# A change to a kernel

A Trainium2 kernel in raw Bass. Each change is traced through the code before it is run; then its result is given, and at the end why.

## The inputs

From the reference program:

~~~python
D_MODEL = 1024
BATCH = 1
SEQ = 1024
DEPTH = 1
CHUNK = 64
Q_BLOCK = 128
PLE_DIM = 256
D_FF = 4 * D_MODEL
EPS = 1e-6
GLA_HEADS = 4
GLA_DK = D_MODEL // 16
GLA_DV = D_MODEL // 8
GLA_GATE_RANK = 16
GLA_TAU = 16.0
GLA_WIDTH = GLA_HEADS * GLA_DV
MLA_HEADS = 8
MLA_NOPE = 64
MLA_ROPE = 32
MLA_V = 64
MLA_QK = MLA_NOPE + MLA_ROPE
MLA_Q_RANK = 256
MLA_KV_RANK = 128
MLA_WIDTH = MLA_HEADS * MLA_V
ROPE_THETA = 10000.0
D_MIX = GLA_WIDTH + MLA_WIDTH
IN_SPLITS = (GLA_HEADS * GLA_DK, GLA_HEADS * GLA_DK, GLA_WIDTH, GLA_GATE_RANK,
             GLA_WIDTH, MLA_Q_RANK, MLA_KV_RANK, MLA_ROPE)
D_IN = (GLA_HEADS * GLA_DK * 2 + GLA_WIDTH * 2 + GLA_GATE_RANK
        + MLA_Q_RANK + MLA_KV_RANK + MLA_ROPE)
CTX_LEN = 256
GRID_W = 64
N_MIXERS = 3
N_ATTN = (DEPTH + 2) // N_MIXERS
N_FNET = (DEPTH + 1) // N_MIXERS
N_RWKV = DEPTH // N_MIXERS
NORM_EPS = 1e-6
DA_HEADS = 8
DA_HEAD_DIM = D_MODEL // DA_HEADS // 2
ROPE_BASE = 10000.0
SUBLN_EPS = 1e-5
FN_GROUPS = 8
def setup_inputs(seed=0):
    out = dict(first_inputs(seed))
    for name, value in second_inputs(seed + 1).items():
        if name != "x":
            out[name + "_2"] = value
    return out
def setup_inputs(seed=0):
    import zlib
    import numpy as np
    out = dict(_drawn_inputs(seed))
    spreads = {}
    factors = {'gla_gate_b': 3.049,
     'mla_q_norm': 7.237,
     'mla_kv_norm': 3.843,
     'qk_norm_q': 6.832,
     'qk_norm_k': 6.745,
     'ple_norm': 4.795,
     'b_ple_gate': 4.874,
     'ctx_2': 8.0,
     'c_ctx_2': 7.507,
     'norm_gain_2': 8.0,
     'ada_b_2': 8.0,
     'final_gain_2': 7.722,
     'da_lam_q_2': 8.0,
     'da_lam_k_2': 8.0,
     'da_subln_gain_2': 22.15}
    for name, (base, spread) in spreads.items():
        noise = np.random.default_rng([zlib.crc32(name.encode()), seed]).standard_normal(out[name].shape)
        drawn = base * np.exp(spread * noise) if base else spread * noise
        out[name] = jnp.asarray(drawn.astype(out[name].dtype))
    for name, factor in factors.items():
        out[name] = (out[name] * factor).astype(out[name].dtype)
    return out
~~~

## The kernel

This version passes the check below. Parts that the changes do not touch are left out, as marked.

~~~python
from contextlib import ExitStack
import concourse.bass as bass
from concourse import mybir
F32 = mybir.dt.float32
F32R = mybir.dt.float32r
I32 = mybir.dt.int32
ALU = mybir.AluOpType
ACT = mybir.ActivationFunctionType
AX = mybir.AxisListType
P = 128
S = 1024
D = 1024
TT = S // P
KT = D // P
NCOL = 512
HALVES = S // NCOL
CTX = 256
CT = CTX // P
EPS = 1e-6
GH, GDK, GDV, GR = 4, 64, 128, 16
MH, MNOPE, MROPE, MV, MQK = 8, 64, 32, 64, 96
MQR, MKVR = 256, 128
DH, DD = 8, 64
D_FF = 4096
LAMBDA_INIT = 0.2
SLOTS = 4
RING = 4
class Tiles:
    def __init__(self):
        self.halves = [None, None]
    def __getitem__(self, at):
        rows, k, cols = at
        half, i = divmod(k, KT // 2)
        return self.halves[half][rows, i, cols]
class Chip:
    def __init__(self, nc, ctx):
        self.nc, self.ctx = nc, ctx
        self.used = []
        self.Xhi, self.Xlo = Tiles(), Tiles()
        self.out_stored = nc.alloc_semaphore("out_stored")
    def sb(self, name, shape, dt=F32, ctx=None):
        return (ctx or self.ctx).enter_context(self.nc.sbuf_tensor(name, shape, dt))
    def hold_x(self, name, ctx, halves=(0, 1)):
# ... lines 44 to 49 stand in the diff
        s = self.nc.alloc_semaphore(name)
        self.used.append(s)
        return s
    def renew_semaphores(self):
        nc, used = self.nc, self.used
        with nc.Block() as block:
            @block.gpsimd
            def _(pool):
                numbers = sorted(s.num for s in used)
                at = 0
                for i in range(1, len(numbers) + 1):
                    if i == len(numbers) or numbers[i] != numbers[i - 1] + 1:
                        nc.gpsimd.sem_clear(range(numbers[at], numbers[i - 1] + 1))
                        at = i
        for s in used:
            nc.release_semaphore(s)
        self.used = []
def constants(nc, chip, a):
# ... lines 68 to 75 left out
    with ExitStack() as ctx:
# ... lines 77 to 91 left out
class Weights:
    def __init__(self, chip, name, ctx, groups, done=None):
# ... lines 94 to 96 left out
        self.hi = c.sb(f"{name}_w_hi", [P, 2, KT, NCOL], F32R, ctx=ctx)
        self.lo = c.sb(f"{name}_w_lo", [P, 2, KT, NCOL], F32R, ctx=ctx)
# ... lines 99 to 104 left out
        self.first = [sum(len(x) for x in groups[:g]) for g in range(len(groups) + 1)]
# ... lines 106 to 108 left out
    def load_chunk(self, sp, n):
# ... lines 110 to 112 left out
        at = 0
        for piece in (ap if isinstance(ap, list) else [ap]):
            w = piece.shape[1]
            sp.dma_start(self.stage[:, n % SLOTS, at:at + w], piece).then_inc(self.loaded[n % SLOTS], 16)
            at += w
    def _loads(self, n):
        return sum(len(ap) if isinstance(ap, list) else 1 for m, (_, _, ap) in enumerate(self.chunks[:n + 1])
# ... lines 120 to 122 left out
        return sum(x.shape[1] for x in ap) if isinstance(ap, list) else ap.shape[1]
# ... lines 124 to 156 left out
def project_and_prepare(nc, chip, a, d):
# ... lines 158 to 178 left out
    RING = 4
# ... lines 180 to 182 left out
    with ExitStack() as ctx:
        sb = lambda n, s, dt=F32: c.sb("pp_" + n, s, dt, ctx=ctx)
        sem = lambda n: c.sem("pp_" + n, ctx)
        free = c.H[:].rearrange("p a n -> p (a n)")
        zc = free[:, 0:TT * ZW].rearrange("p (t n) -> p t n", t=TT)
        at = TT * ZW
# ... lines 189 to 195 left out
        with ExitStack() as early:
            rows = c.sb("pp_rows", [P, 4, D], ctx=early)
# ... lines 198 to 200 left out
        ring = sb("ring", [P, RING, NCOL])
# ... lines 202 to 222 left out
        v_hi, v_lo = sb("v_hi", [P, MH, MV], F32R), sb("v_lo", [P, MH, MV], F32R)
# ... lines 224 to 230 left out
        z_loaded = [sem(f"z_loaded{i}") for i in range(SLOTS)]
        w_loaded = [sem(f"w_loaded{i}") for i in range(2 * SLOTS)]
        w_hi_ready, w_lo_ready = sem("w_hi_ready"), sem("w_lo_ready")
        result_ready, copied, z_stored = sem("result_ready"), sem("copied"), sem("z_stored")
        stored = [sem(f"stored{i}") for i in range(RING)]
# ... lines 236 to 280 left out
        def _(sp):
            def load_z(k):
                r = slice(k * P, (k + 1) * P)
                if k >= SLOTS:
                    sp.wait_ge(w_lo_ready, k - SLOTS + 1)
                sp.dma_start(stage[:, k % SLOTS, 0:GR], w_in[r, g_low:g_r]).then_inc(z_loaded[k % SLOTS], 16)
                sp.dma_start(stage[:, k % SLOTS, GR:ZW], w_in[r, c_q:c_q + ZW - GR]).then_inc(z_loaded[k % SLOTS], 16)
            def load(g, k):
                sp.wait_ge(w_lo_ready, SLOTS + k // 2 + 1 if g == 1 else (g - 1) * KT + k + 1)
                sp.dma_start(piece_stage[:, k], w_in[k * P:(k + 1) * P, first_col[g]:first_col[g] + GW])\
                    .then_inc(w_loaded[k], 16)
            def load_x(t):
                if t >= 4:
                    sp.wait_ge(x_scaled, t - 3)
                sp.dma_start(rows[:, t % 4], a["x"][0, t * P:(t + 1) * P, :]).then_inc(x_loaded[t], 16)
# ... lines 296 to 310 left out
            for n, place in enumerate(u_rows):
                load_x(4 + n)
                sp.dma_start(w_f[:, n, 0:place.shape[1]], place).then_inc(u_loaded[n], 16)
# ... lines 314 to 316 left out
            def store_values(t):
                sp.wait_ge(v_lo_ready, t + 1)
                sp.dma_start(d["mv_hi"][:, t].rearrange("h p v -> p h v"), v_hi[:].bitcast(F32)).then_inc(v_out, 16)
                sp.dma_start(d["mv_lo"][:, t].rearrange("h p v -> p h v"), v_lo[:].bitcast(F32)).then_inc(v_out, 16)
# ... lines 321 to 349 left out
        def _(pool):
            def split_lo(g, k):
                raw, _, _ = staged(g, k)
                pool.wait_ge(w_hi_ready, g * KT + k + 1)
                nc.gpsimd.tensor_tensor(w_lo[:, k, columns(g)], raw, w_hi[:, k, columns(g)].bitcast(F32), ALU.subtract)\
                    .then_inc(w_lo_ready, 1)
# ... lines 356 to 406 left out
        def _(act):
            def split_hi(g, k):
                raw, arrived, count = staged(g, k)
                act.wait_ge(arrived, count)
                if g:
                    act.wait_ge(result_ready, first_out[max(g - 1, 1)])
                nc.scalar.activation(w_hi[:, k, columns(g)], raw, ACT.Copy).then_inc(w_hi_ready, 1)
            def split_up(n):
                act.wait_ge(u_loaded[n], 16)
                nc.scalar.activation(u_dst[n][0], w_f[:, n, 0:u_rows[n].shape[1]], ACT.Copy).then_inc(u_hi_ready, 1)
            def store(n):
                _, held, place = result(n)
                act.wait_ge(copied, n + 1)
                act.dma_start(place, held).then_inc(stored[n % RING], 16)
            def take(n):
                g, o = outs[n]
                act.wait_ge(result_ready, n + 1)
# ... lines 424 to 433 left out
                if n - first_out[1] >= RING:
                    act.wait_ge(stored[n % RING], 16 * stores_at(n - RING))
# ... lines 436 to 526 left out
            for i in range(RING):
                n = max(m for m in range(first_out[1], len(outs)) if m % RING == i)
                act.wait_ge(stored[i], 16 * stores_at(n))
# ... lines 530 to 688 left out
        def _(pe):
            def project(s):
# ... lines 691 to 698 left out
                for k in range(part * KT // parts, (part + 1) * KT // parts):
                    if o == 0:
                        pe.wait_ge(w_lo_ready, g * KT + k + 1)
# ... lines 702 to 713 left out
                if part == parts - 1:
                    last.then_inc(result_ready, 1)
# ... lines 716 to 777 left out
def gated_linear_attention(nc, chip, a, d):
    c = chip
    CH = 4
    UT = CH * P
    UNITS = [(h, p) for h in range(TT // CH) for p in range(GH // 2)]
# ... lines 783 to 785 left out
    CHUNKS = len(UNITS) * CH
    BLOCKS = ([(0, 0, P, 0, P)] + [(1, at, 64, 0, 64) for at in range(0, P, 64)] +
              [(NQ - 1, at, 32, 0, 32) for at in range(0, P, 32)] + [(2, at, 16, 16, 16) for at in range(0, P, 32)])
    with ExitStack() as ctx:
        sb = lambda n, s, dt=F32: c.sb("gla_" + n, s, dt, ctx=ctx)
        sem = lambda n: c.sem("gla_" + n, ctx)
# ... lines 792 to 813 left out
        on = sb("on", [P, 2, CH, 2 * GDV])
# ... lines 815 to 825 left out
        loaded, mask_loaded, v_loaded, gate_loaded = (
            sem(x) for x in ("loaded", "mask_loaded", "v_loaded", "gate_loaded"))
        qk_loaded = [sem(f"qk_loaded{i}") for i in range(2)]
# ... lines 829 to 849 left out
        def _(sp):
# ... lines 851 to 862 left out
            ):
                sp.dma_start(place, src).then_inc(s, 16)
# ... lines 865 to 886 left out
        def _(pool):
# ... lines 888 to 896 left out
            def prep(u, part):
                h, p = UNITS[u]
                kk = kT[:, p, h * UT:(h + 1) * UT]
                pool.wait_ge(qk_loaded[h], 32)
                if u >= 2 and part == 1:
                    pool.wait_ge(st_used, 2 * CH * (u - 1))
                for need, src, dst in ((), ((1, expo[:, 0], 0), (2, expo[:, 1], 1)), ((3, expo[:, 0], 2), (5, expn[:], 3)),
                                       ((7, expo[:, 1], 4),))[part]:
                    pool.wait_ge(exp_ready, 7 * u + need)
                    nc.gpsimd.tensor_tensor(ks[:, u % 2, dst], kk, src, ALU.mult).then_inc(k_used, 1)
# ... lines 907 to 919 left out
        def _(act):
            act.wait_ge(gl_turned, 1)
            nc.scalar.activation(glowT[:, 0:NCOL], banks[0][0:GR, :], ACT.Copy).then_inc(gl_ready, 1)
            nc.scalar.activation(glowT[:, NCOL:S], banks[1][0:GR, :], ACT.Copy).then_inc(gl_ready, 1)
# ... lines 924 to 965 left out
            def keys(n):
# ... lines 967 to 1007 left out
        def _(dve):
# ... lines 1009 to 1021 left out
            def prep(u, part):
# ... lines 1023 to 1025 left out
                dve.wait_ge(qk_loaded[h], 32)
                def decayed(i, need, src):
                    dve.wait_ge(exp_ready, 7 * u + need)
                    nc.vector.tensor_tensor(qs[:, par, i], qq, src, ALU.mult).then_inc(q_used, 1)
# ... lines 1030 to 1069 left out
            def advance(n):
# ... lines 1071 to 1074 left out
                for hd in range(2):
                    rows, cols = slice(64 * hd, 64 * hd + 64), slice(GDV * hd, GDV * (hd + 1))
# ... lines 1077 to 1138 left out
        def _(pe):
# ... lines 1140 to 1153 left out
            def scores(n):
# ... lines 1155 to 1165 left out
                for lv, at, n_s, ahead, n_t in BLOCKS:
                    at_s, at_t = i * P + at, i * P + at + ahead
                    for hd in range(2):
                        rows = slice(64 * hd, 64 * hd + 64)
# ... lines 1170 to 1229 left out
            pe.wait_ge(v_loaded, 16)
# ... lines 1231 to 1245 left out
def latent_attention(nc, chip, a, d):
    c = chip
    HEADS_OUT = GH * GDV // P
    QT = S // P
    PER = QT // 2
    U = MH * PER
    G = U // 2
    KB = QT + 1
    CHUNKS = 3
    BUF = 4
# ... lines 1256 to 1262 left out
        cut = (late + 1) // 2
# ... lines 1264 to 1269 left out
        for base, place, keys in ((W, 0, QT - r), (0, QT - r, r + 2)):
# ... lines 1271 to 1275 left out
    with ExitStack() as ctx:
        sb = lambda n, s, dt=F32: c.sb("ma_" + n, s, dt, ctx=ctx)
        sem = lambda n: c.sem("ma_" + n, ctx)
        q_hi, q_lo = sb("q_hi", [MQK, 2, S], F32R), sb("q_lo", [MQK + 1, 2, S], F32R)
        k_hi, k_lo = sb("k_hi", [MQK + 1, 2, S], F32R), sb("k_lo", [MQK, 2, S], F32R)
        v = sb("v", [P, 2, TT, 2, MV], F32R)
        prob = sb("prob", [P, BUF, KB * P])
        pT_hi, pT_lo = sb("pT_hi", [P, 2, KB + 1, W], F32R), sb("pT_lo", [P, 2, KB + 1, W], F32R)
        o_low, o_sum = sb("o_low", [MV, NCOL]), sb("o_sum", [P, NCOL])
        low_score, sums, inv = (sb(x, [P, U, 2]) for x in ("low_score", "sums", "inv"))
# ... lines 1286 to 1290 left out
        qk_loaded, v_loaded = [[sem(f"{x}{i}") for i in range(2)] for x in ("qk_loaded", "v_loaded")]
# ... lines 1292 to 1309 left out
        def _(sp):
            for h in range(MH):
                if h >= 2:
                    sp.wait_ge(scored, 2 * PER * (h - 1))
                for place, src in ((q_hi[:, h % 2], d["mqk_hi"][0, h]), (k_hi[0:MQK, h % 2], d["mqk_hi"][1, h]),
                                   (k_lo[:, h % 2], d["mqk_lo"][1, h]), (q_lo[0:MQK, h % 2], d["mqk_lo"][0, h])):
                    sp.dma_start(place.bitcast(F32), src).then_inc(qk_loaded[h % 2], 16)
                if h >= 2:
                    sp.wait_ge(o_ready, 2 * (h - 1))
                for place, src in ((v[:, h % 2, :, 0], d["mv_hi"][h].rearrange("t p v -> p t v")),
                                   (v[:, h % 2, :, 1], d["mv_lo"][h].rearrange("t p v -> p t v"))):
                    sp.dma_start(place.bitcast(F32), src).then_inc(v_loaded[h % 2], 16)
                if h == 1:
                    sp.dma_start(c.H[:], a["x"][0].rearrange("(t p) n -> p t n", p=P)).then_inc(x_loaded, 16)
            for i in range(2):
                for place, at in ((c.mod_bias[:, i], 0), (mod_scale[:, i], D)):
                    sp.dma_start(place, d["mod_row"][i, at:at + D].rearrange("(k p) -> p k", p=P)).then_inc(mod_loaded, 16)
# ... lines 1327 to 1354 left out
        def _(pe):
            pe.wait_ge(mask_copied, 4)
            def score(u, z):
                h = u // PER
                s = h % 2
                qt, blocks, _ = parts(u)[z]
                if u % PER == 0 and z == 0:
                    pe.wait_ge(qk_loaded[s], 64 * (h // 2 + 1))
# ... lines 1363 to 1367 left out
                keys = blocks * P
                tile = score_tile(u, z)
                for at in range(0, keys, NCOL):
                    end = min(at + NCOL, keys)
# ... lines 1372 to 1391 left out
            def values(n):
# ... lines 1393 to 1395 left out
                if half == 0:
                    pe.wait_ge(lo_ready, CHUNKS * n)
                    if g:
                        pe.wait_ge(o_sum_ready, g)
                    if 2 * g % PER == 0:
                        pe.wait_ge(v_loaded[s], 32 * (h // 2 + 1))
# ... lines 1402 to 1427 left out
        def _(act):
# ... lines 1429 to 1434 left out
            def exp(u, z):
                _, blocks, first = parts(u)[z]
                act.wait_ge(low_score_ready, 2 * u + z + 1)
                if u >= BUF:
                    act.wait_ge(turned, CHUNKS * (u - BUF + 1))
# ... lines 1440 to 1442 left out
            def high(u, i):
                m = CHUNKS * u + i
                _, blocks, place, b = chunk(u, i)
# ... lines 1446 to 1475 left out
        def _(dve):
# ... lines 1477 to 1481 left out
            def invert(u):
                dve.wait_ge(exp_ready, 2 * u + 2)
                nc.vector.reciprocal(inv[:, u], sums[:, u]).then_inc(inv_ready, 1)
            def low(u, i):
                m = CHUNKS * u + i
                _, blocks, place, b = chunk(u, i)
# ... lines 1488 to 1515 left out
def residual_to_differential(nc, chip, a, d):
# ... lines 1517 to 1529 left out
    DP_AT = PROJ2_AT + PK
# ... lines 1531 to 1534 left out
    DPG = len(GROUPS)
    CHUNKS = DP_AT + DPG * KT
# ... lines 1537 to 1545 left out
    N = len(outs)
    done_at = [sum(x[0] <= p for x in outs) for p in range(DPG)]
    first_of = [sum(x[0] < p for x in outs) for p in range(DPG)]
    ropes = [n for n in range(N) if outs[n][1] in ("q", "k")]
# ... lines 1550 to 1552 left out
    has_low = [x[1] != "z" for x in outs]
    lows_upto = [sum(has_low[:n + 1]) for n in range(N)]
# ... lines 1555 to 1560 left out
    with ExitStack() as ctx:
        sb = lambda n, s, dt=F32: c.sb("rm_" + n, s, dt, ctx=ctx)
        sem = lambda n: c.sem("rm_" + n, ctx)
# ... lines 1564 to 1570 left out
        with ExitStack() as early:
            h_hi, h_lo = (c.sb(f"rm_h_{x}", [P, FT, S], F32R, ctx=early) for x in ("hi", "lo"))
        with ExitStack() as middle:
            ple = lambda n, s, dt=F32: c.sb("rm_" + n, s, dt, ctx=middle)
            pT_hi, pT_lo = ple("pT_hi", [P, PK, S], F32R), ple("pT_lo", [P, PK, S], F32R)
            proj_hi, proj_lo = ple("proj_hi", [P, PK, NCOL], F32R), ple("proj_lo", [P, PK, NCOL], F32R)
            bias, logit = ple("bias", [P, D]), ple("logit", [P, 2, NCOL])
        ctx_hi, ctx_lo = (c.sb(f"ctx_{x}", [P, KT, CTX], F32R, ctx=ctx) for x in ("hi", "lo"))
# ... lines 1579 to 1593 left out
        w_hi_ready, w_lo_ready = sem("w_hi_ready"), sem("w_lo_ready")
# ... lines 1595 to 1603 left out
        gate_ready, proj_ready, logit_ready, sig_ready, mul_ready, ple_added, full_ready = (
            sem(x) for x in ("gate_ready", "proj_ready", "logit_ready", "sig_ready", "mul_ready", "ple_added", "full_ready"))
        ctx_loaded = [sem(f"ctx_loaded{j}") for j in range(CT)]
        dsem = lambda n: c.sem("dp_" + n, ctx)
        result_ready = dsem("result_ready")
        copied, roped, product_ready, sine_ready = dsem("copied"), dsem("roped"), dsem("product_ready"), dsem("sine_ready")
# ... lines 1610 to 1615 stand in the diff
                half, k = divmod(n, KT)
                return w_out[k * P:(k + 1) * P, half * NCOL:(half + 1) * NCOL]
            if n < GATE_AT:
                g, x = divmod(n - MLP_AT, 2 * KT)
                which, k = divmod(x, KT)
                if which == 0:
# ... lines 1622 to 1630 left out
            cols = slice(half * NCOL, (half + 1) * NCOL)
# ... lines 1632 to 1647 left out
        tok_of = lambda t: slice(t * P, (t + 1) * P)
        cols_of = lambda half: slice(half * NCOL, (half + 1) * NCOL)
# ... lines 1650 to 1655 left out
        def columns(n):
            _, kind, f, at = outs[n]
            return slice(S, S + CTX) if kind == "context" else cols_of(at)
        width = lambda n: CTX if outs[n][1] == "context" else NCOL
        def stored_before(engine, n):
            if n >= 2:
                engine.wait_ge(stored[n % 2], 16 * sum(1 + has_low[m] for m in range(n % 2, n, 2)))
# ... lines 1663 to 1668 left out
        def _(sp):
            def load(n):
                if n >= SLOTS:
                    sp.wait_ge(w_lo_ready, n - SLOTS + 1)
                sp.dma_start(stage[:, n % SLOTS], rows(n)).then_inc(loaded[n % SLOTS], 16)
# ... lines 1674 to 1702 left out
            def store(n):
                p, kind, f, at = outs[n]
                i = n % 2
                for part, t in enumerate((out_hi, out_lo)[:1 + has_low[n]]):
# ... lines 1707 to 1709 left out
                    if kind == "v":
                        held = held.rearrange("p (h n) -> p h n", h=4)
                        place = d[("dv_hi", "dv_lo")[part]][h:h + 4, :, at, :].rearrange("h p n -> p h n")
                    elif kind == "q":
                        place = d["dq"][h, part, :, columns(n)]
                    elif kind == "z":
                        place = d["dz"][h, :, columns(n)]
                    else:
                        place = d[("dk_hi", "dk_lo")[part]][h].rearrange("z p s -> (z p) s")[:, columns(n)]
                    sp.dma_start(place, held).then_inc(stored[i], 16)
            for n in range(N):
                p = outs[n][0]
                m = dp_chunk(p + 1, n - first_of[p] + 2)
                if n - first_of[p] < KT and m < CHUNKS:
# ... lines 1724 to 1728 left out
                if n == FT + KT - 1:
                    load_context(1)
                if n in rope_index:
                    if rope_index[n] in changes:
                        load_table(rope_index[n])
# ... lines 1734 to 1742 stand in the diff
                hi, lo = parts(n)
                pool.wait_ge(w_hi_ready, n + 1)
                if n >= DP_AT and sorted_columns((n - DP_AT) // KT):
                    for b in range(2):
                        last = nc.gpsimd.tensor_tensor(pair_member(lo, b, True), pair_member(stage[:, n % SLOTS], b, False),
                                                       pair_member(hi, b, True).bitcast(F32), ALU.subtract)
                    last.then_inc(w_lo_ready, 1)
                    return
                nc.gpsimd.tensor_tensor(lo, stage[:, n % SLOTS], hi.bitcast(F32), ALU.subtract).then_inc(w_lo_ready, 1)
# ... lines 1752 to 1769 left out
            def shifted_low(t):
                for b in range(2):
                    pool.wait_ge(full_ready, 2 * t + b + 1)
                    hi, lo = ((ctx_hi, ctx_lo) if t >= TT else (c.Xhi.halves[b], c.Xlo.halves[b]))
                    ks = slice(4 * b, 4 * b + 4) if t >= TT else slice(0, 4)
                    tok = tok_of(t - TT if t >= TT else t)
                    nc.gpsimd.tensor_tensor(lo[:, ks, tok], full[b].rearrange("p (k n) -> p k n", n=P),
                                            hi[:, ks, tok].bitcast(F32), ALU.subtract).then_inc(x_lo_ready[2], 1)
# ... lines 1778 to 1797 left out
            for n in range(dp_chunk(3, 0), CHUNKS):
                split_lo(n)
        @block.scalar
        def _(act):
            def split(n):
                act.wait_ge(loaded[n % SLOTS], 16 * (n // SLOTS + 1))
                hi, _ = parts(n)
# ... lines 1805 to 1807 left out
                elif p >= 2:
                    act.wait_ge(result_ready, done_at[p - 2])
                if p >= 0 and sorted_columns(p):
                    for b in range(2):
                        last = nc.scalar.activation(pair_member(hi, b, True), pair_member(stage[:, n % SLOTS], b, False),
# ... lines 1813 to 1815 left out
                nc.scalar.activation(hi, stage[:, n % SLOTS], ACT.Copy).then_inc(w_hi_ready, 1)
# ... lines 1817 to 1880 left out
            def copy(n):
                r = rope_index[n]
                act.wait_ge(result_ready, n + 1)
# ... lines 1884 to 1888 left out
            def high(n):
# ... lines 1890 to 1892 left out
                else:
                    act.wait_ge(result_ready, n + 1)
# ... lines 1895 to 1944 left out
        def _(dve):
# ... lines 1946 to 2048 left out
            def rotate(n):
                r = rope_index[n]
                i = r % 2
                dve.wait_ge(table_loaded, 32 * (1 + sum(y <= r for y in changes)))
# ... lines 2053 to 2058 left out
            def low(n):
                dve.wait_ge(hi_ready, n + 1)
                stored_before(dve, n)
                lo, hi = (t[:, n % 2, 0:width(n)] for t in (out_lo, out_hi))
# ... lines 2063 to 2065 left out
                else:
                    nc.vector.tensor_tensor(lo, source(n), hi, ALU.subtract).then_inc(lo_ready, 1)
# ... lines 2068 to 2075 left out
        def _(pe):
# ... lines 2077 to 2086 left out
            def by_tile(bank, t, slot, signal, first=None):
                product(nc, bank[:], [((c.Xhi[:, k, tok_of(t)], c.Xlo[:, k, tok_of(t)]),
                                       (w_hi[:, slot, k], w_lo[:, slot, k])) for k in range(KT)], NCOL, signal,
                        (lambda k: pe.wait_ge(w_lo_ready, first + k + 1)) if first is not None else None)
# ... lines 2091 to 2097 left out
            for g in range(G):
                for o in range(UP):
# ... lines 2100 to 2107 left out
                    product(nc, up_bank[n % 3][:],
                            [((w_hi[:, 0, k, f * P:(f + 1) * P], w_lo[:, 0, k, f * P:(f + 1) * P]),
                              (c.Xhi[:, k, cols_of(h)], c.Xlo[:, k, cols_of(h)])) for k in range(KT)], NCOL, up_ready,
                            (lambda k: pe.wait_ge(w_lo_ready, up_chunk(g, k) + 1)) if o == 0 else None)
                    if n == 0:
                        turn(0, TT - 1)
                for o in range(DOWN):
# ... lines 2115 to 2124 left out
                    product(nc, down_bank[n % 5][:],
# ... lines 2126 to 2128 left out
                            (lambda j: pe.wait_ge(w_lo_ready, down_chunk(g, HALVES * j + half) + 1)) if o < HALVES else None)
# ... lines 2130 to 2145 left out
            def project(n):
# ... lines 2147 to 2154 left out
                product(nc, proj_bank[n % 2][:],
                        [((pT_hi[:, k, tok_of(t)], pT_lo[:, k, tok_of(t)]), (proj_hi[:, k], proj_lo[:, k]))
                         for k in range(PK)], NCOL, proj_ready,
                        (lambda k: pe.wait_ge(w_lo_ready, proj_chunk(half, k) + 1)) if t == 0 else None)
# ... lines 2159 to 2172 left out
            def result(n):
                p, kind, f, at = outs[n]
                if n >= NBANK:
# ... lines 2176 to 2178 left out
                    elif has_low[m]:
# ... lines 2180 to 2196 left out
                product(nc, dp_bank[n % NBANK][:, 0:width(n)], terms, width(n), result_ready,
                        (lambda k: pe.wait_ge(w_lo_ready, dp_chunk(p, k) + 1)) if n == first_of[p] else None)
            pe.wait_ge(x_lo_ready[2], TT)
            for n in range(N):
# ... lines 2201 to 2210 left out
def differential_attention(nc, chip, a, d):
    c = chip
    K = S + CTX
    KB = K // P
    QT = S // P
    N = DH * QT
    CHUNKS = -(-KB // 4)
    BUF = 4
    PIECES = [(at, min(at + NCOL, K)) for at in range(0, K, NCOL)]
    STEPS = range(-3, N + 2)
    HALF = (range(0, KB // 2), range(KB // 2, KB))
# ... lines 2222 to 2242 stand in the diff
        inv_ready, ratio_ready, rest_scaled, prob_ready = (
            sem(x) for x in ("inv_ready", "ratio_ready", "rest_scaled", "prob_ready"))
        turned, hi_ready, lo_ready = sem("turned"), sem("hi_ready"), sem("lo_ready")
        o_ready, o_copied, o_added = sem("o_ready"), sem("o_copied"), sem("o_added")
        o_stored = [sem(f"o_stored{i}") for i in range(2)]
        block = ctx.enter_context(nc.Block())
        turn_bank = lambda i: bank_a if i == 0 else bank_b
        def bank_a_read(engine, n):
            p, half = divmod(n - 3, 2)
# ... lines 2252 to 2286 stand in the diff
        def _(pe):
            def score(n, z):
                h, qt = divmod(n, QT)
                s = h % 2
                if qt == 0:
                    if h == 0:
                        pe.wait_ge(z_loaded[z], 16 * 6)
                    elif z == 0:
                        pe.wait_ge(qk_loaded[s], 16 * 12 * ((h + 1) // 2 if s else h // 2))
                if n:
# ... lines 2297 to 2304 stand in the diff
                    pe.wait_ge(prob_ready, n + 1)
                    if n >= 3:
                        bank_a_read(pe, n)
                elif i == 2:
                    pe.wait_ge(lo_ready, CHUNKS * n + 2)
                elif n:
                    pe.wait_ge(lo_ready, CHUNKS * n)
                for j in range(4 * i, min(4 * i + 4, KB)):
                    last = nc.tensor.transpose(turn_bank(i)[:, (j % 4) * P:(j % 4 + 1) * P],
                                               prob[:, n % BUF, 0, j * P:(j + 1) * P], c.ident[:])
                last.then_inc(turned, 1)
            def values(n):
# ... lines 2317 to 2319 left out
                if half == 0:
                    if pair == 0:
                        pe.wait_ge(v_loaded[s], 32 * (h // 2 + 1))
                if n < N:
                    pe.wait_ge(lo_ready, CHUNKS * n + 1)
                else:
                    pe.wait_ge(lo_ready, CHUNKS * N)
# ... lines 2327 to 2333 stand in the diff
            for n in STEPS:
                if 0 <= n < N:
                    turn(n, 0)
                    turn(n, 1)
                if n + 3 < N:
                    score(n + 3, 0)
                if n >= 2:
                    values(n)
                if 0 <= n < N:
                    turn(n, 2)
                if n + 3 < N:
# ... lines 2345 to 2350 stand in the diff
                act.wait_ge(low_score_ready, 2 * n + z + 1)
                if n >= BUF:
                    act.wait_ge(turned, CHUNKS * (n - BUF + 1))
                nc.scalar.activation(prob[:, n % BUF, z], scores[z][:, 0:K], ACT.Exp, scale=-1.0,
                                     bias=low_score[:, n, z:z + 1], accum_out=sums[:, n, z:z + 1])\
                    .then_inc(exp_ready, 1)
            def high(n, i):
                j, e = 4 * i, min(4 * i + 4, KB)
                act.wait_ge(turned, CHUNKS * n + i + 1)
                if i == 0 and n % 2 == 0 and n >= 4:
                    act.wait_ge(o_ready, n - 2)
                nc.scalar.activation(aT_hi[:, n // 2 % 2, j:e, (n % 2) * P:(n % 2 + 1) * P],
                                     turn_bank(i)[:, 0:(e - j) * P].rearrange("p (j q) -> p j q", q=P),
                                     ACT.Copy).then_inc(hi_ready, 1)
            def out(n):
# ... lines 2366 to 2370 left out
                nc.scalar.activation(o_sb[:, m % 2, 2 * i * P:2 * (i + 1) * P], bank_a[:, 0:2 * P], ACT.Copy)\
                    .then_inc(o_copied, 1)
            for n in STEPS:
                if 0 <= n < N:
                    high(n, 0)
                    high(n, 1)
                if 0 <= n + 2 < N:
# ... lines 2378 to 2380 left out
                if 0 <= n < N:
                    high(n, 2)
                if n + 3 < N:
                    exp(n + 3, 0)
        @block.gpsimd
        def _(pool):
            for n in range(N):
                pool.wait_ge(ratio_ready, n + 1)
                p0, p1 = prob[:, n % BUF, 0], prob[:, n % BUF, 1]
                nc.gpsimd.tensor_scalar(p1, p1, ratio[:, n:n + 1], 1.0, ALU.mult, ALU.mult).then_inc(rest_scaled, 1)
# ... lines 2391 to 2393 left out
        def _(dve):
            dve.wait_ge(lam_loaded, 32)
            nc.vector.tensor_tensor(lam_prod[:], lam_in[:, 0], lam_in[:, 1], ALU.mult).then_inc(lam_step, 1)
            dve.wait_ge(lam_step, 1)
            nc.vector.tensor_reduce(out=lam_sum[:], in_=lam_prod[:], op=ALU.add, axis=AX.X).then_inc(lam_summed, 1)
# ... lines 2399 to 2403 left out
            def row_min(n, z):
                dve.wait_ge(scored, 2 * n + z + 1)
                nc.vector.tensor_reduce(out=low_score[:, n, z:z + 1], in_=scores[z][:, 0:K], op=ALU.min,
                                        axis=AX.X).then_inc(low_score_ready, 1)
            def weigh(n):
                dve.wait_ge(exp_ready, 2 * n + 2)
                nc.vector.reciprocal(inv[:, n:n + 1], sums[:, n, 1:2]).then_inc(inv_ready, 1)
                dve.wait_ge(inv_ready, n + 1)
                nc.vector.tensor_scalar(ratio[:, n:n + 1], inv[:, n:n + 1], sums[:, n, 0:1], lam[:], ALU.mult, ALU.mult)\
                    .then_inc(ratio_ready, 1)
            def low(n, i):
                j, e = 4 * i, min(4 * i + 4, KB)
                dve.wait_ge(hi_ready, CHUNKS * n + i + 1)
                q = slice((n % 2) * P, (n % 2 + 1) * P)
                nc.vector.tensor_tensor(aT_lo[:, n // 2 % 2, j:e, q],
                                        turn_bank(i)[:, 0:(e - j) * P].rearrange("p (j q) -> p j q", q=P),
                                        aT_hi[:, n // 2 % 2, j:e, q].bitcast(F32), ALU.subtract).then_inc(lo_ready, 1)
            def add(n):
# ... lines 2422 to 2426 left out
                nc.vector.tensor_tensor(o, bank_a[:, 0:2 * P], o, ALU.add).then_inc(o_added, 1)
# ... lines 2428 to 2441 left out
def head_norm_project(nc, chip, a, d, out):
# ... lines 2443 to 2448 left out
    N = HALVES * DH
    PACK = 4
    ZS = 4
    with ExitStack() as ctx:
        sb = lambda n, s, dt=F32: c.sb("hp_" + n, s, dt, ctx=ctx)
        sem = lambda n: c.sem("hp_" + n, ctx)
# ... lines 2455 to 2460 left out
        rows = sb("rows", [PACK, PACK, P])
# ... lines 2462 to 2472 left out
        z_loaded = [sem(f"z_loaded{i}") for i in range(ZS)]
# ... lines 2474 to 2476 left out
        result_ready, gated, added, norm_summed, mean_ready, rstd_ready, out_ready = (
            sem(x) for x in ("result_ready", "gated", "added", "norm_summed", "mean_ready", "rstd_ready", "out_ready"))
# ... lines 2479 to 2483 left out
        def _(sp):
# ... lines 2485 to 2488 left out
            def load_z(n):
# ... lines 2490 to 2492 left out
                sp.dma_start(z[:, n % ZS], d["dz"][h, :, half * NCOL:(half + 1) * NCOL]).then_inc(z_loaded[n % ZS], 16)
# ... lines 2494 to 2509 left out
            sp.wait_ge(y_ready, N - 2)
# ... lines 2511 to 2517 left out
        def _(pool):
# ... lines 2519 to 2521 left out
            def by_z(n):
                pool.wait_ge(scaled, n + 1)
                pool.wait_ge(z_loaded[n % ZS], 16 * (n // ZS + 1))
# ... lines 2525 to 2585 left out
        def _(pe):
# ... lines 2587 to 2611 left out
            def by_head(half, h):
# ... lines 2613 to 2615 left out
                for i in range(QT2):
# ... lines 2617 to 2622 left out
                    if h == DH - 1:
                        last.then_inc(result_ready, 1)
# ... lines 2625 to 2656 left out
        def _(dve):
# ... lines 2658 to 2660 left out
            nc.vector.tensor_copy(rows[:], c.ident[0:PACK, 0:PACK].unsqueeze(2).to_broadcast([PACK, PACK, P]))\
# ... lines 2662 to 2670 left out
            def low(n):
                half, h = divmod(n, DH)
                cols = slice(half * NCOL, (half + 1) * NCOL)
# ... lines 2674 to 2676 left out
            def add(n):
                half, g, t = outs[n]
                cols = slice(g * NCOL, (g + 1) * NCOL)
                dve.wait_ge(result_ready, n + 1)
# ... lines 2681 to 2704 left out
            low(N - 1)
# ... lines 2706 to 2715 left out
def program(nc, a, out):
    with ExitStack() as ctx:
        ctx.enter_context(nc.allow_non_contiguous_dma(reason="gains and transposed results"))
        c = Chip(nc, ctx)
        def scratch(name, shape):
            return nc.dram_tensor(name, shape, F32, kind="Internal").ap()
        d = {
            "zc": scratch("zc", [TT, P, GR]), "gqk": scratch("gqk", [4, P, S]),
            "gv": scratch("gv", [TT, P, NCOL]), "gr": scratch("gr", [TT, P, NCOL]),
            "mqk_hi": scratch("mqk_hi", [2, MH, MQK, S]), "mqk_lo": scratch("mqk_lo", [2, MH, MQK, S]),
            "mv_hi": scratch("mv_hi", [MH, TT, P, MV]), "mv_lo": scratch("mv_lo", [MH, TT, P, MV]),
            "dq": scratch("dq", [DH, 2, P, S]),
            "dk_hi": scratch("dk_hi", [DH, 2, DD, S + CTX]), "dk_lo": scratch("dk_lo", [DH, 2, DD, S + CTX]),
            "dv_hi": scratch("dv_hi", [DH, P, TT + CT, P]), "dv_lo": scratch("dv_lo", [DH, P, TT + CT, P]),
            "dz": scratch("dz", [DH, P, S]), "do": scratch("do", [DH, P, S]),
# ... lines 2731 to 2736 stand in the diff
        with ExitStack() as x_ctx:
            c.hold_x("xa", x_ctx, halves=(0,))
            gated_linear_attention(nc, c, a, d)
            c.hold_x("xb", x_ctx, halves=(1,))
            c.renew_semaphores()
# ... lines 2742 to 2748 stand in the diff
            c.hold_x("x2", x_ctx)
            head_norm_project(nc, c, a, d, out)
_INS = ["x", "p", "positions", "attn_norm", "w_in", "gla_gate_w2", "gla_gate_b", "gla_out_norm", "mla_q_norm",
        "mla_w_uq", "mla_kv_norm", "mla_w_ukv", "qk_norm_q", "qk_norm_k", "w_out", "mlp_norm", "w_mlp_up",
        "w_mlp_down", "ple_norm", "w_ple_gate", "b_ple_gate", "w_ple_proj", "c_2", "ctx_2", "c_ctx_2",
        "norm_gain_2", "ada_w_2", "ada_b_2", "final_gain_2", "da_w_in_2", "da_lam_q_2", "da_lam_k_2",
        "da_subln_gain_2", "da_w_out_2"]
def shape_constants():
    import numpy as np
    f = np.float32
    inv = (f(10000.0) ** (-np.arange(0, MROPE, 2, dtype=f) / f(MROPE))).astype(f)
    n = np.arange(S)
# ... lines 2761 to 2765 left out
    return {"inv_freq": inv[None], "da_cos": feature_rows(cos, cos), "da_sin": feature_rows(-sin, sin),
            "gla_causal": (s <= t).astype(f)}
def kernel(**inputs):
# ... lines 2769 to 2773 left out
    for name, array in [(n, inputs[n]) for n in _INS] + list(shape_constants().items()):
        array = np.ascontiguousarray(array)
        arrays[f"in_{name}"] = array
        args[name] = nc.dram_tensor(f"in_{name}", array.shape, mybir.dt.from_np(array.dtype),
                                    kind="ExternalInput").ap()
    out = nc.dram_tensor("out", (1, S, D), F32, kind="ExternalOutput").ap()
# ... lines 2780 to 2782 left out
~~~

## The check

Each version is built for the chip and then run in the instruction-level simulator with its race detector on. The run must end, and the outputs must be finite and agree with the reference within bounds. A version can fail by a data race, a semaphore race, a deadlock, NaN or inf, wrong values, a read of memory that it has not written, or a refusal by the build. The simulator fills memory that was never written with NaN and refuses most reads of bytes that still belong to an earlier tile. The race detector takes semaphore waits and drains, with what follows from them, as order. Queue order serves between TensorE's matmuls and transposes, except in the row-tile case below; on another engine it does not order a compute instruction's write after an earlier compute instruction's read, whatever the distance. It also counts as data races, when nothing orders them, two engines on one PSUM bank and 32-partition quadrant, reads included; two matmuls from different row tiles of one tiling mode into one bank and quadrant; and two Pool instructions in which different Q7 cores both read or both write the same 16 partitions, the cores being counted from each operand's start partition. A wait on an engine's compute instruction covers its earlier compute instructions. Most reads of SBUF or PSUM bytes last written under another tensor's name are refused, padding included.

## Change 1, to the kernel above

~~~diff
--- before.py
+++ after.py
@@ -44,6 +44,38 @@
         for i in halves:
             self.Xhi.halves[i] = self.sb(f"{name}_hi{i}", [P, KT // 2, S], F32R, ctx)
             self.Xlo.halves[i] = self.sb(f"{name}_lo{i}", [P, KT // 2, S], F32R, ctx)
+    def place_differential(self):
+        keys = S + CTX
+        with ExitStack() as ctx:
+            sb = lambda name, shape, dt=F32: self.sb("da_" + name, shape, dt, ctx)
+            sb("sums_place", [P, DH * TT, 2])
+            prob, aT_lo = sb("prob", [P, 4, 2, keys]), sb("aT_lo", [P, 2, keys // P, 2 * P], F32R)
+            low_score, inv, ratio = sb("low_score", [P, DH * TT, 2]), sb("inv", [P, DH * TT]), sb("ratio", [P, DH * TT])
+            lam_in, lam_prod = sb("lam_in", [P, 2, 2, DD]), sb("lam_prod", [P, 2, DD])
+            sb("space_a", [P, 256])
+            q0 = sb("q0", [P, 2, S], F32R)
+            k_hi0, v_hi0 = sb("k_hi0", [P, 2, keys], F32R), sb("v_hi0", [P, keys // P, P], F32R)
+            sb("space_b", [P, 256])
+            q1, v_hi1 = sb("q1", [P, 2, S], F32R), sb("v_hi1", [P, keys // P, P], F32R)
+            sb("space_c", [P, 768])
+            k_lo0, v_lo0 = sb("k_lo0", [P, 2, keys], F32R), sb("v_lo0", [P, keys // P, P], F32R)
+            k_hi1, k_lo1 = sb("k_hi1", [P, 2, keys], F32R), sb("k_lo1", [P, 2, keys], F32R)
+            v_lo1 = sb("v_lo1", [P, keys // P, P], F32R)
+            aT_hi = sb("aT_hi", [P, 2, keys // P, 2 * P], F32R)
+            o_sb = sb("o_sb", [P, 2, NCOL])
+        self.da = dict(prob=prob, aT_lo=aT_lo, aT_hi=aT_hi, low_score=low_score, inv=inv, ratio=ratio, lam_in=lam_in,
+                       lam_prod=lam_prod, o_sb=o_sb, q=(q0, q1), k_hi=(k_hi0, k_hi1), k_lo=(k_lo0, k_lo1),
+                       v_hi=(v_hi0, v_hi1), v_lo=(v_lo0, v_lo1))
+    def load_head(self, sp, d, h, z, signal):
+        q, k_hi, k_lo = (self.da[x][h % 2] for x in ("q", "k_hi", "k_lo"))
+        hi, lo = d["dk_hi"][h, z], d["dk_lo"][h, z]
+        rows = slice(z * DD, (z + 1) * DD)
+        for place, src in ((q[0:DD, z], d["dq"][h, 0, rows]), (q[DD:P, z], d["dq"][h, 1, rows]),
+                           (k_hi[0:DD, z], hi), (k_hi[DD:P, z], hi), (k_lo[0:DD, z], lo), (k_lo[DD:P, z], lo)):
+            sp.dma_start(place.bitcast(F32), src).then_inc(signal, 16)
+    def load_values(self, sp, d, h, signal):
+        for place, src in ((self.da["v_hi"][h % 2], d["dv_hi"][h]), (self.da["v_lo"][h % 2], d["dv_lo"][h])):
+            sp.dma_start(place[:].bitcast(F32), src).then_inc(signal, 16)
     def banks(self, name, ctx, n=8):
         return [ctx.enter_context(self.nc.psum_tensor(f"{name}{i}", [P, NCOL], F32)) for i in range(n)]
     def sem(self, name, ctx):
@@ -1610,6 +1642,7 @@
         hi_ready, lo_ready, table_loaded = dsem("hi_ready"), dsem("lo_ready"), dsem("table_loaded")
         swap_loaded = [dsem(f"swap_loaded{i}") for i in range(2)]
         stored = [dsem(f"stored{i}") for i in range(2)]
+        c.z_loaded, c.v_loaded = [[dsem(f"{x}{i}") for i in range(2)] for x in ("z_loaded", "v_loaded")]
         block = ctx.enter_context(nc.Block())
         def rows(n):
             if n < MLP_AT:
@@ -1734,9 +1767,18 @@
                     swap(n)
                 if n >= 1:
                     store(n - 1)
+                if n == done_at[-2]:
+                    sp.wait_ge(result_ready, n)
+                    sp.wait_ge(w_lo_ready, CHUNKS)
+                    for i in range(2):
+                        sp.wait_ge(stored[i], 16 * sum(1 + has_low[m] for m in range(i, n, 2)))
+                for z in range(2):
+                    if n == done_at[-2] + 1 + z:
+                        c.load_head(sp, d, 0, z, c.z_loaded[z])
+                if n == done_at[-2] + 3:
+                    c.load_values(sp, d, 0, c.v_loaded[0])
             store(N - 1)
-            for i in range(2):
-                sp.wait_ge(stored[i], 16 * sum(1 + has_low[m] for m in range(i, N, 2)))
+        c.dp_stored = [(stored[i], 16 * sum(1 + has_low[m] for m in range(i, N, 2))) for i in range(2)]
         @block.gpsimd
         def _(pool):
             def split_lo(n):
@@ -2222,21 +2264,17 @@
     with ExitStack() as ctx:
         sb = lambda n, s, dt=F32: c.sb("da_" + n, s, dt, ctx=ctx)
         sem = lambda n: c.sem("da_" + n, ctx)
-        q = sb("q", [P, 2, 2, S], F32R)
-        k_hi, k_lo = sb("k_hi", [P, 2, 2, K], F32R), sb("k_lo", [P, 2, 2, K], F32R)
-        v_hi, v_lo = sb("v_hi", [P, 2, KB, P], F32R), sb("v_lo", [P, 2, KB, P], F32R)
-        prob = sb("prob", [P, BUF, 2, K])
-        aT_hi, aT_lo = sb("aT_hi", [P, 2, KB, 2 * P], F32R), sb("aT_lo", [P, 2, KB, 2 * P], F32R)
-        low_score, inv, ratio = sb("low_score", [P, N, 2]), sb("inv", [P, N]), sb("ratio", [P, N])
+        sb("place", [P, 42880])
+        q, k_hi, k_lo, v_hi, v_lo = (c.da[x] for x in ("q", "k_hi", "k_lo", "v_hi", "v_lo"))
+        prob, aT_hi, aT_lo = (c.da[x] for x in ("prob", "aT_hi", "aT_lo"))
+        low_score, inv, ratio = (c.da[x] for x in ("low_score", "inv", "ratio"))
         sums = c.da_sums
-        lam_in, lam_prod = sb("lam_in", [P, 2, 2, DD]), sb("lam_prod", [P, 2, DD])
+        lam_in, lam_prod, o_sb = (c.da[x] for x in ("lam_in", "lam_prod", "o_sb"))
         lam_sum, lam_exp, lam = sb("lam_sum", [P, 2]), sb("lam_exp", [P, 2]), sb("lam", [P, 1])
-        o_sb = sb("o_sb", [P, 2, NCOL])
         scores = [ctx.enter_context(nc.psum_tensor(f"da_scores{i}", [P, 3 * NCOL], F32)) for i in range(2)]
         bank_a, bank_b = c.banks("da_turn", ctx, 2)
-        z_loaded = [sem(f"z_loaded{i}") for i in range(2)]
+        z_loaded, v_loaded = c.z_loaded, c.v_loaded
         qk_loaded = [sem(f"qk_loaded{i}") for i in range(2)]
-        v_loaded = [sem(f"v_loaded{i}") for i in range(2)]
         lam_loaded, lam_step, lam_summed, lam_exped = (
             sem("lam_loaded"), sem("lam_step"), sem("lam_summed"), sem("lam_exped"))
         scored, low_score_ready, exp_ready = sem("scored"), sem("low_score_ready"), sem("exp_ready")
@@ -2252,35 +2290,22 @@
             engine.wait_ge(o_added if half else o_copied, p + 1)
         @block.sync
         def _(sp):
-            def load_qk(h, z, signal):
-                s = h % 2
-                hi, lo = d["dk_hi"][h, z], d["dk_lo"][h, z]
-                rows = slice(z * DD, (z + 1) * DD)
-                for place, src in ((q[0:DD, s, z], d["dq"][h, 0, rows]), (q[DD:P, s, z], d["dq"][h, 1, rows]),
-                                   (k_hi[0:DD, s, z], hi), (k_hi[DD:P, s, z], hi),
-                                   (k_lo[0:DD, s, z], lo), (k_lo[DD:P, s, z], lo)):
-                    sp.dma_start(place.bitcast(F32), src).then_inc(signal, 16)
-            def load_v(h):
-                s = h % 2
-                for place, src in ((v_hi[:, s], d["dv_hi"][h]), (v_lo[:, s], d["dv_lo"][h])):
-                    sp.dma_start(place.bitcast(F32), src).then_inc(v_loaded[s], 16)
-            load_qk(0, 0, z_loaded[0])
-            load_qk(0, 1, z_loaded[1])
             sp.dma_start(lam_in[:, 0], a["da_lam_q_2"].to_broadcast([P, 2, DD])).then_inc(lam_loaded, 16)
             sp.dma_start(lam_in[:, 1], a["da_lam_k_2"].to_broadcast([P, 2, DD])).then_inc(lam_loaded, 16)
-            load_v(0)
-            load_qk(1, 0, qk_loaded[1])
-            load_qk(1, 1, qk_loaded[1])
-            load_v(1)
+            for signal, count in c.dp_stored:
+                sp.wait_ge(signal, count)
+            c.load_head(sp, d, 1, 0, qk_loaded[1])
+            c.load_head(sp, d, 1, 1, qk_loaded[1])
+            c.load_values(sp, d, 1, v_loaded[1])
             for m in range(N // 4):
                 h, half = divmod(m, 2)
                 sp.wait_ge(o_added, 2 * (m + 1))
                 sp.dma_start(d["do"][h, :, half * NCOL:(half + 1) * NCOL], o_sb[:, m % 2]).then_inc(o_stored[m % 2], 16)
                 if half and h + 2 < DH:
                     sp.wait_ge(scored, 2 * QT * (h + 1))
-                    load_qk(h + 2, 0, qk_loaded[h % 2])
-                    load_qk(h + 2, 1, qk_loaded[h % 2])
-                    load_v(h + 2)
+                    c.load_head(sp, d, h + 2, 0, qk_loaded[h % 2])
+                    c.load_head(sp, d, h + 2, 1, qk_loaded[h % 2])
+                    c.load_values(sp, d, h + 2, v_loaded[h % 2])
             for i in range(2):
                 sp.wait_ge(o_stored[i], 16 * (N // 8))
         @block.tensor
@@ -2297,8 +2322,8 @@
                     pe.wait_ge(exp_ready, 2 * n + z - 1)
                 for at, end in PIECES:
                     for i, k in enumerate((k_hi, k_lo)):
-                        last = nc.tensor.matmul(scores[z][:, at:end], q[:, s, z, qt * P:(qt + 1) * P],
-                                                k[:, s, z, at:end], start=(i == 0), stop=(i == 1))
+                        last = nc.tensor.matmul(scores[z][:, at:end], q[s][:, z, qt * P:(qt + 1) * P],
+                                                k[s][:, z, at:end], start=(i == 0), stop=(i == 1))
                 last.then_inc(scored, 1)
             def turn(n, i):
                 if i == 0:
@@ -2327,7 +2352,7 @@
                     bank_a_read(pe, n)
                 for j in HALF[half]:
                     for x, y in ((v_hi, aT_hi), (v_hi, aT_lo), (v_lo, aT_hi)):
-                        last = nc.tensor.matmul(bank_a[:, 0:2 * P], x[:, s, j], y[:, p % 2, j],
+                        last = nc.tensor.matmul(bank_a[:, 0:2 * P], x[s][:, j], y[:, p % 2, j],
                                                 start=(j == HALF[half][0] and x is v_hi and y is aT_hi),
                                                 stop=(j == HALF[half][-1] and x is v_lo))
                 last.then_inc(o_ready, 1)
@@ -2345,6 +2370,8 @@
                     score(n + 3, 1)
         @block.scalar
         def _(act):
+            for signal, count in c.dp_stored:
+                act.wait_ge(signal, count)
             act.wait_ge(lam_summed, 1)
             nc.scalar.activation(lam_exp[:], lam_sum[:], ACT.Exp).then_inc(lam_exped, 1)
             def exp(n, z):
@@ -2731,6 +2758,7 @@
             "mod_row": scratch("mod_row", [2, 3 * D]),
         }
         constants(nc, c, a)
+        c.place_differential()
         with ExitStack() as x_ctx:
             c.hold_x("x1", x_ctx)
             project_and_prepare(nc, c, a, d)
@@ -2742,7 +2770,6 @@
             latent_attention(nc, c, a, d)
             c.renew_semaphores()
             residual_to_differential(nc, c, a, d)
-        c.renew_semaphores()
         c.da_sums = c.sb("da_sums", [P, DH * TT, 2])
         differential_attention(nc, c, a, d)
         with ExitStack() as x_ctx:
~~~

### Trace

1. The hunks, in order.
 - `place_differential` allocates the differential tensors of `self.da` in a stack that closes at once. `load_head` and `load_values` are the shared loaders.
 - Residual block: new semaphores `c.z_loaded` and `c.v_loaded`. The SP loop gains waits and the head 0 loads near `done_at[-2]`. The final waits on `stored` go, and `c.dp_stored` carries their counts.
 - Differential: one `place` of 42880 words, handles from `c.da`, `lam_*` behind it. SP drops its head 0 loads and waits on `dp_stored` before head 1. PE indexes `q[s]`, `k[s]`, `x[s]`. ACT waits on `dp_stored` first.
 - Program: calls `place_differential` after `constants`, and removes one `renew_semaphores`.

2. Does `place` cover the handles? Bytes per partition: prob 40960, aT_lo 20480 (61440), low_score 512, inv 256, ratio 256 (62464), lam_in 1024, lam_prod 512 (64000), space_a 1024 (65024), q0 8192 (73216), k_hi0 10240, v_hi0 5120 (88576), space_b 1024 (89600), q1 8192, v_hi1 5120 (102912), space_c 3072 (105984), k_lo0 10240, v_lo0 5120 (121344), k_hi1 and k_lo1 20480, v_lo1 5120 (146944), aT_hi 20480 (167424), o_sb 4096 (171520). The total is 42880 × 4. `sums_place` is 64 × 2 × 4 = 512 bytes, the size of `da_sums`, which is allocated first at the same base once `x_ctx` has closed. The addresses agree.

3. Does the space fit? The three spacers add 5120 bytes to the old set. 512 + 171520 = 172032, and `c.H` holds 8 × 1024 words, 32768 bytes, giving 204800. Three small `lam` tensors and a 512-byte identity bring it near 205.4 thousand. The Trainium skill's SBUF page gives about 208 KiB usable, 212992 bytes. About 7.5 thousand remain for constants whose lines are left out. No excess shows, but the whole total cannot be formed.

4. Where does head 0 land during the residual phase? X takes four tensors of 4 × 1024 × 4 = 16384 bytes, offsets 0 to 65536. q0 starts at 512 + 65024 = 65536, just past X. q0 is 8192 bytes, the size of `stage` with 4 slots of 512 words. k_hi0, v_hi0 and space_b make 16384, one `w_hi` slot of KT × NCOL words. q1, v_hi1 and space_c make the second. k_lo0 and v_lo0 take 15360 at offset 106496, inside a first `w_lo` slot. The residual declarations are left out, but all four sizes fit the order stage, w_hi, w_lo. Head 0 then touches only stage and slot 0.

5. Are those bytes dead at the early load? At `n == done_at[-2]` SP waits `result_ready >= n`, so every product of groups 0 to DPG-2 has ended and PE no longer reads the slot of group DPG-2. It also waits `w_lo_ready >= CHUNKS`, so Pool's last read of stage and `hi` is over, and ACT's read and write precede it through `w_hi_ready`. The last group must live in slot 1. The parity follows if DPG is even. `GROUPS` is left out; 4096 projection columns by 512 would give 8, so the last group would be 7, slot 1.

6. Can the wait for CHUNKS hang? SP issues chunk `dp_chunk(p + 1, n - first_of[p] + 2)`. Trips 0 to 5 of group DPG-2 issue k = 2 to 7 of the last group, and trips 6 and 7 of group DPG-3 issue its k = 0 and 1. All are issued before trip `done_at[-2]`. ACT's split waits `result_ready >= done_at[p - 2]`, an older group. PE cannot give result `done_at[-2]` without all last-group `w_lo` chunks, so ACT must issue those splits before any work that needs it. Earlier outputs need only stores up to n-1, and `store(n - 1)` stands before the new wait. No cycle is seen.

7. Is the DRAM read of head 0 ordered after its stores? SP waits on both `stored[i]` for `16 * sum(1 + has_low[m])` over m < n. All stores issued by then have m ≤ n-1, so the count is exact and means all landed, as the DMA page requires of a full increment. Only last-group outputs remain. If these are "v" of later heads, they write parts of `dv_hi` and `dv_lo` that head 0 does not read. The groups' text is left out.

8. Do the later trips exist? Head 0 is issued at `done_at[-2] + 1`, `+ 2` and `+ 3`. With more than 3 outputs in the last group, +3 is below N. Signals: six DMAs on each `z_loaded[z]` give 96, and PE waits `16 * 6`. Two on `v_loaded[0]` give 32, and PE waits 32 for h = 0. Head 2 brings 64 for `32 * (2 // 2 + 1)`. Head 1: 12 DMAs on `qk_loaded[1]` give 192 = `16 * 12 * 1`. Last, h = 7: loads 1, 3, 5 and 7 give 768 = 192 × 4. All match.

9. Does leaving out `renew_semaphores` break a count? Differential semaphores are allocated anew beside the residual ones, and nothing is cleared, so `c.z_loaded` and `dp_stored` keep their values. Residual, differential and head phases now share the pool without release. Printed names suggest fewer in total than the 256 on the core, of which some are reserved, though the full list is left out. No name repeats: the residual ones start `dp_`.

10. What do unfinished stores of the last outputs meet? They read `out_hi` and `out_lo` after the residual block. Block exit orders engines, since the head phase follows the differential phase with no renewal between. DMAs stay open.
 - SP writes lam_in at 512 + 62464 = 62976, inside X; PE has finished with X. It does not meet the out buffers.
 - Head 1 loads follow the `dp_stored` waits.
 - ACT's aT_hi (147456 to 167936) and o_sb (to 172032) follow ACT's waits.
 - DVE's low_score, inv, ratio, lam_prod and aT_lo are inside X. Pool rescales prob, also in X.
 - DVE writes `lam_sum` at 172032 and waits only on lam_loaded and lam_step. Would out_hi lie there? stage and the weights end at 139264, and ctx_hi with ctx_lo add 16384, to 155648. Two out tensors placed next would end at 163840, below it. The declaration is left out, so this is the one open exposure.

11. Do names hold? q0, k_hi0, k_lo0, v_hi0 and v_lo0 are written by DMA under their `da_` names and read by PE under the same. `place` and the spacers are never written or read. Handles used after their stack closes already occur with `h_hi` in `early`. Residual tensors are not read at those bytes after the load, by step 5.

12. Are the PE operands legal? `q[s][:, z, qt * P:(qt + 1) * P]` is [128, 128] and `k[s][:, z, at:end]` is at most 512 wide; `x[s][:, j]` is [128, 128]. They hold the same values as before, now in separate tensors. K = 128 is unchanged, as are the PSUM banks. The slot reuse waits, `scored` at 16(h + 1) and `o_added`, are unchanged for h + 2. The last waits on `o_stored` also stand.

13. Weighing. The riskiest access is the head 0 load into stage and weight slot 0 while the last group is multiplying; `sp.wait_ge(result_ready, n)` with `sp.wait_ge(w_lo_ready, CHUNKS)` closes it, given the layout the sizes match exactly. The remaining doubt is a race on unseen placement: `lam_sum` against a last store, or the slot parity. The forecast is a pass.

Verdict before the run: it passes the check (chance of passing: 77 in 100).

### Result

The version passed the check. It also gave the right result on a Trainium2 chip.

## Why change 1 passed

A near version failed with a data race:

~~~text
RaceCondition: Single-core race (core 0)
WRITE(da_k_lo1) without proper synchronization with prior op READ(rm_act_r) that updates dp_stored0 to 1088, but this WRITE only waited on dp_stored0 >= 1056 since its last clear or decrement (8 increments before that are not counted). Both are SDMA packets (numbered per (queue, engine) ring, over the whole run, in the order their producers registered them): prior is packets on HWDGE queue of SP (qSPDynamicHW) engines 0,1,2,3,4,5,6,7,8,9,10,11,12,13,14,15 (#743 on engine 0); current is packets on HWDGE queue of SP (qSPDynamicHW) engines 0,1,2,3,4,5,6,7,8,9,10,11,12,13,14,15 (#758 on engine 0): [cut]
[cut]
~~~

From that version to this one:

~~~diff
--- before.py
+++ after.py
@@ -2265,5 +2265,5 @@
         sb = lambda n, s, dt=F32: c.sb("da_" + n, s, dt, ctx=ctx)
         sem = lambda n: c.sem("da_" + n, ctx)
-        sb("place", [P, 43136])
+        sb("place", [P, 42880])
         q, k_hi, k_lo, v_hi, v_lo = (c.da[x] for x in ("q", "k_hi", "k_lo", "v_hi", "v_lo"))
         prob, aT_hi, aT_lo = (c.da[x] for x in ("prob", "aT_hi", "aT_lo"))
@@ -2293,9 +2293,9 @@
             sp.dma_start(lam_in[:, 0], a["da_lam_q_2"].to_broadcast([P, 2, DD])).then_inc(lam_loaded, 16)
             sp.dma_start(lam_in[:, 1], a["da_lam_k_2"].to_broadcast([P, 2, DD])).then_inc(lam_loaded, 16)
+            for signal, count in c.dp_stored:
+                sp.wait_ge(signal, count)
             c.load_head(sp, d, 1, 0, qk_loaded[1])
             c.load_head(sp, d, 1, 1, qk_loaded[1])
             c.load_values(sp, d, 1, v_loaded[1])
-            for signal, count in c.dp_stored:
-                sp.wait_ge(signal, count)
             for m in range(N // 4):
                 h, half = divmod(m, 2)
@@ -2371,4 +2371,6 @@
         @block.scalar
         def _(act):
+            for signal, count in c.dp_stored:
+                act.wait_ge(signal, count)
             act.wait_ge(lam_summed, 1)
             nc.scalar.activation(lam_exp[:], lam_sum[:], ACT.Exp).then_inc(lam_exped, 1)
~~~

The change lets the last residual stores stay in flight past the end of their block. It removes the SP wait on `stored[i]` after `store(N - 1)` and carries the counts in `c.dp_stored`. The easiest place to break was the next phase's first write over the output buffers.

The near version issued `c.load_head(sp, d, 1, 0, qk_loaded[1])` and its two neighbours before the `dp_stored` loop. Its message names that pair. The write of `da_k_lo1` overlaps a store still reading `rm_act_r`, whose completion takes `dp_stored0` to 1088, while only 1056 had been waited for. That is 32, or two completions, short. Both are DMAs on SP's queue, and the Trainium skill's DMA page says one queue does not order them; the full semaphore count does.

Here `sp.wait_ge(signal, count)` stands before the head 1 loads, with the full final count. ACT has the same wait first. It likely guards ACT's writes, such as `aT_hi`, which depend on head 0 alone; the near version lacked it as well, but its printed message names only the SP write, so no run isolates ACT's wait.

The head 0 loads come earlier still, under `sp.wait_ge(result_ready, n)`, `sp.wait_ge(w_lo_ready, CHUNKS)` and the `stored` waits. The smaller `place` moves only the `lam` tensors behind it.

The trace in hindsight. The forecast was right. Step 10 decided it with "Head 1 loads follow the `dp_stored` waits", though step 13 ranked the head 0 load as riskiest.

Step 10 is false in "Two out tensors placed next would end at 163840", counted from a start at 155648. The message has `rm_act_r` overlapping `da_k_lo1`, which spans 132096 to 142336 on the trace's own base. The stored bytes therefore reach below 142336.

Step 9 is false in "the residual ones start `dp_`": `sem` there prefixes `rm_`, and only `dsem` gives `dp_`. No clash follows.

Steps 3, 4, 5, 6, 7 and 9 rested partly on left-out lines. The pass settles for the simulator the space, the slot parity, the semaphore supply and the `lam_sum` doubt.

To carry over. When a phase's closing waits on its stores are removed, list every later write, by DMA or engine, that lands on the stored buffers, and check that each one's issuer first waits for the full final count, or is ordered after an engine that has, and not only for a count taken before the last stores.
